# A change to a kernel

A Trainium2 kernel in Tile. Each change is traced through the code before it is run; then its result is given, and at the end why.

## The inputs

From the reference program:

~~~python
D_MODEL = 2048
BATCH = 1
SEQ = 128
DEPTH = 4
DEC_BATCH = 1
DEC_SEQ = 256
PAST_LEN = 128
GRID_W = 64
N_MIXERS = 3
HEAD_DIM = 128
EPS = 1e-6
NEG_INF = -1e30
ROPE_THETA = 10000.0
WIN_HEADS = D_MODEL // HEAD_DIM
WIN_KV_HEADS = WIN_HEADS // 4
WIN_WIDTH = WIN_HEADS * HEAD_DIM
WIN_KV_WIDTH = WIN_KV_HEADS * HEAD_DIM
WINDOW = 128
BLOCK = 128
NAT_HEADS = D_MODEL // HEAD_DIM
NAT_WIDTH = NAT_HEADS * HEAD_DIM
NAT_ROWS = 8
NAT_COLS = 16
NAT_QCOLS = 16
NAT_KCOLS = NAT_QCOLS + NAT_COLS
GMLP_WIDTH = 2 * D_MODEL
GMLP_GROUPS = 16
CHUNK = 128
kernel_name = 'hybrid_diffusion_prefix_step'
_drawn_inputs = setup_inputs
def setup_inputs(seed: int = 0) -> dict:
    key = jax.random.key(seed)
    ks = iter(jax.random.split(key, 32))
    nrm = lambda shape: jax.random.normal(next(ks), shape, jnp.float32)
    n_win, n_nat, n_gm = _n_of_kind(0), _n_of_kind(1), _n_of_kind(2)
    d = D_MODEL
    return {
        'x_prompt': nrm((BATCH, SEQ, d)),
        'x_sample': nrm((DEC_BATCH, DEC_SEQ, d)),
        'cache_win_k': nrm((DEC_BATCH, n_win, PAST_LEN, WIN_KV_HEADS, HEAD_DIM)),
        'cache_win_v': nrm((DEC_BATCH, n_win, PAST_LEN, WIN_KV_HEADS, HEAD_DIM)),
        'cache_nat_k': nrm((DEC_BATCH, n_nat, PAST_LEN, NAT_HEADS, HEAD_DIM)),
        'cache_nat_v': nrm((DEC_BATCH, n_nat, PAST_LEN, NAT_HEADS, HEAD_DIM)),
        'c': nrm((DEC_BATCH, d)),
        'c_ctx': nrm((d,)),
        'norm_g': 1.0 + 0.02 * nrm((DEPTH, d)),
        'w_ada': nrm((DEPTH, d, 3 * d)) * (0.2 * d ** -0.5),
        'b_ada': 0.02 * nrm((DEPTH, 3 * d)),
        'win_w_in': nrm((n_win, d, 2 * WIN_WIDTH + 2 * WIN_KV_WIDTH)) * d ** -0.5,
        'win_q_norm': 1.0 + 0.02 * nrm((n_win, HEAD_DIM)),
        'win_k_norm': 1.0 + 0.02 * nrm((n_win, HEAD_DIM)),
        'win_sink': nrm((n_win, WIN_HEADS)),
        'win_w_out': nrm((n_win, WIN_WIDTH, d)) * WIN_WIDTH ** -0.5,
        'nat_w_in': nrm((n_nat, d, 4 * NAT_WIDTH)) * d ** -0.5,
        'nat_q_norm': 1.0 + 0.02 * nrm((n_nat, HEAD_DIM)),
        'nat_k_norm': 1.0 + 0.02 * nrm((n_nat, HEAD_DIM)),
        'nat_rel_bias': 0.5 * nrm((n_nat, NAT_HEADS, 2 * NAT_ROWS - 1, 2 * NAT_COLS - 1)),
        'nat_w_out': nrm((n_nat, NAT_WIDTH, d)) * NAT_WIDTH ** -0.5,
        'gmlp_w_in': nrm((n_gm, d, 3 * GMLP_WIDTH)) * d ** -0.5,
        'gmlp_ln_g': 1.0 + 0.02 * nrm((n_gm, GMLP_WIDTH)),
        'gmlp_ln_b': 0.02 * nrm((n_gm, GMLP_WIDTH)),
        'gmlp_w_s': nrm((n_gm, GMLP_GROUPS, CHUNK, CHUNK)) * CHUNK ** -0.5,
        'gmlp_b_s': 1.0 + 0.02 * nrm((n_gm, GMLP_GROUPS, CHUNK)),
        'gmlp_w_out': nrm((n_gm, GMLP_WIDTH, d)) * GMLP_WIDTH ** -0.5,
    }
def setup_inputs(seed=0):
    import zlib
    import numpy as np
    out = dict(_drawn_inputs(seed))
    spreads = {}
    factors = {'cache_win_k': 8.0,
     'cache_win_v': 8.0,
     'cache_nat_k': 8.0,
     'cache_nat_v': 8.0,
     'norm_g': 2.816,
     'win_q_norm': 8.0,
     'win_k_norm': 2.699,
     'win_sink': 64.0,
     'win_w_out': 3.019,
     'nat_q_norm': 8.0,
     'nat_k_norm': 2.992,
     'nat_rel_bias': 8.0,
     'nat_w_out': 4.09,
     'gmlp_ln_g': 8.0,
     'gmlp_ln_b': 8.0,
     'gmlp_b_s': 8.0}
    for name, (base, spread) in spreads.items():
        noise = np.random.default_rng([zlib.crc32(name.encode()), seed]).standard_normal(out[name].shape)
        drawn = base * np.exp(spread * noise) if base else spread * noise
        out[name] = __import__('jax').numpy.asarray(drawn.astype(out[name].dtype))
    for name, factor in factors.items():
        out[name] = (out[name] * factor).astype(out[name].dtype)
    return out
~~~

## The kernel

This version passes the check below. Parts that the changes do not touch are left out, as marked.

~~~python
from itertools import chain
import concourse.bass as bass
import concourse.tile as tile
from concourse import mybir
from concourse.masks import make_identity
F32 = mybir.dt.float32
F32R = mybir.dt.float32r
BF16 = mybir.dt.bfloat16
AF = mybir.ActivationFunctionType
ALU = mybir.AluOpType
AX = mybir.AxisListType
P = 128
T = 384
D = 2048
EPS = 1e-6
NEG = -1e30
NR, NH, NL = 4, 3, 3
ADA_SLACK = 1.2
HEAD_GAP = (3, 4, 4, 3)
WO_AT = (5, 10)
MAIN_CP = (2, 3)
R_AT = (1, 3, 5, 6, 8, 9, 11, 12)
TAIL = 2
PE_ADA = {1: (4, 5, 6, 7), 2: (6, 7), 3: (6, 7)}
CUT = (4, 7, 10)
RD, PD = 5, 2
NPAIR, NXP = 9, 4
def _bcast(ap, axis, n):
    a = [list(x) for x in ap.ap]
    a.insert(axis, [0, n])
    return bass.AP(ap.tensor, ap.offset, a)
class Net:
    def __init__(self, tc, pool, psum, dram, a):
        self.tc, self.nc, self.a = tc, tc.nc, a
        self.pe_t = self.dve_t = self.act_t = self.slot_t = 0.0
        self.lr = {}
        def t(name, cols, dt=F32):
            return pool.tile([P, cols], dt, name=name, tag=name)
        self.pool, self.seq = pool, 0
        self.hH, self.hL = t("hH", 16 * T, F32R), t("hL", 16 * T, F32R)
        self.pm, self.px = list(range(NPAIR)), []
        self.xt = [None] * NXP
        self.raw = [t(f"raw{i}", 1024) for i in range(NR)]
        self.H = [t(f"H{i}", 1024, F32R) for i in range(NH)]
        self.L = [t(f"L{i}", 1024, F32R) for i in range(NL)]
        self.araw = [None, None]
        self.cbc = t("cbc", 2048)
        self.qT = t("qT", 2 * T, F32R)
        self.aux = t("aux", 1536)
        self.junk = t("junk", 1024, BF16)
        self.ident = t("ident", P)
        self.identR = t("identR", P, F32R)
        self.ones = t("ones", P)
        self.mask = t("mask", 256, F32R)
        self.sel = t("sel", 4)
        self.spad = t("spad", 64)
        self.sT = t("sT", 32)
        self.normg = t("normg", 64)
        self.bada = t("bada", 192)
        self.sink = t("sink", 32)
        self.gk, self.gq = t("gk", P), t("gq", P)
        self.ada = [t(f"ada{i}", 96) for i in range(2)]
        self.accA = t("accA", 32)
        self.Av = [t(f"Av{i}", 32) for i in range(2)]
        self.st = [t(f"st{i}", 12) for i in range(6)]
        self.st_i = 0
        self.sm = [t(f"sm{i}", 24) for i in range(2)]
        self.cqs = [t(f"cq{i}", 12) for i in range(4)]
        self.c12 = t("c12", 12)
        self.bn = t("bn", 3 * 8 * 6)
        self.mv = t("mv", 6)
        self.bk = [psum.tile([P, 512], F32, name=f"bk{i}", tag=f"bk{i}") for i in range(8)]
        self.srow = dram.tile([2, D], F32, name="srow", tag="srow")
        self.xs = dram.tile([P, 16 * T], F32, name="xs", tag="xs")
        self.misc = []
        self.headq, self.heads, self.head_gap = [], [], 99
        self.heads_done = 0
        self.convq, self.conv_limit, self.conv_done, self.burst = [], 0, 0, 1
        self.ada_half, self.ada_wait, self.ada_hold = -1, 0, False
        self.units, self.uw, self.ua, self.ur, self.nd, self.pos = [], 0, 0, 0, 0, 0
        self.r_done = self.r_bank = None
    @staticmethod
    def _n(ap):
        n = 1
        for s in ap.shape[1:]:
            n *= s
        return n
    def dma(self, out, in_):
        self.nc.sync.dma_start(out, in_)
    def _v(self, cost):
        self.dve_t = max(self.dve_t, self.slot_t) + cost
    def mm(self, out, lhsT, rhs, start, stop, **kw):
        self.pe_t += max(self._n(rhs) * (4 if rhs.dtype == F32 else 1), 128) / 2400 + 0.003
        self.nc.tensor.matmul(out, lhsT, rhs, start=start, stop=stop, **kw)
    def mm3(self, out, aH, aL, bH, bL, start, stop):
        self.mm(out, aH, bH, start, False)
        self.mm(out, aH, bL, False, False)
        self.mm(out, aL, bH, False, stop)
    def tr(self, out, in_):
        self.pe_t += 0.084
        self.nc.tensor.transpose(out, in_, self.ident)
    def vtt(self, out, in0, in1, op):
        self._v(self._n(out) / 960 + 0.07)
        self.nc.vector.tensor_tensor(out=out, in0=in0, in1=in1, op=op)
    def vts(self, out, in0, s1, s2, op0, op1=None):
        self._v(self._n(out) / 1920 + 0.13)
        if op1 is None:
            self.nc.vector.tensor_scalar(out=out, in0=in0, scalar1=s1, scalar2=None, op0=op0)
        else:
            self.nc.vector.tensor_scalar(out=out, in0=in0, scalar1=s1, scalar2=s2, op0=op0, op1=op1)
    def vstt(self, out, in0, s, in1, op0, op1):
        self._v(self._n(out) / 960 + 0.13)
        self.nc.vector.scalar_tensor_tensor(out=out, in0=in0, scalar=s, in1=in1, op0=op0, op1=op1)
    def vttr(self, out, in0, in1, op0, op1, scalar, acc):
        self._v(self._n(out) / 960 + 0.13)
        self.nc.vector.tensor_tensor_reduce(out=out, in0=in0, in1=in1, op0=op0, op1=op1, scale=1.0,
                                            scalar=scalar, accum_out=acc)
    def vcopy(self, out, in_):
        self._v(self._n(out) / 960 + 0.07)
        self.nc.vector.tensor_copy(out, in_)
    def vmax(self, out, in_):
        self._v(self._n(in_) / 960 + 0.07)
        self.nc.vector.tensor_reduce(out=out, in_=in_, op=ALU.max, axis=AX.X)
    def act(self, out, in_, f=AF.Copy, **kw):
        self.act_t = max(self.act_t, self.slot_t) + self._n(in_) / 1190 + (0.25 if kw else 0.1)
        self.nc.scalar.activation(out, in_, f, **kw)
    def ev(self, out, in_):
        if self.act_t <= self.dve_t:
            self.act(out, in_)
        else:
            self.vcopy(out, in_)
    def split(self, h, l, src):
        self.act(h, src)
        self.vtt(l, src, h.bitcast(F32), ALU.subtract)
    def pow(self, out, in_):
        n = self._n(out)
        self.nc.gpsimd.tensor_tensor(out=out, in0=in_, in1=self.c12[:, :n], op=ALU.pow)
    def new(self, tag, cols, dt=F32):
        self.seq += 1
        return self.pool.tile([P, cols], dt, name=f"{tag}_{self.seq}", tag=tag)
    def palloc(self, pref="m", dt=F32):
        for p in ((self.px, self.pm) if pref == "x" else (self.pm, self.px)):
            if p:
                i = p.pop(0)
                return i, self.new(f"pair{i}", 1536, dt)
        raise RuntimeError("no pair free")
    def prel(self, pr):
        i = pr[0]
        (self.pm if i < NPAIR else self.px).append(i)
    def scratch(self):
        a, b, c, d = (self.new(n, 896) for n in ("Pt", "PH", "PTH", "PLT"))
        self.S, self.rbc = d[:, :T], d[:, T:2 * T]
        self.sqs, self.diag = (b[:, :T], c[:, 512:896]), b[:, T:2 * T]
        self.htmp = [a[:, :T], a[:, T:2 * T], b[:, :T]]
        self.arow = c[:, :256]
    def xc(self, b):
        return self.xt[b // 4][:, b % 4 * T:(b % 4 + 1) * T]
    def stat(self):
        self.st_i = (self.st_i + 1) % len(self.st)
        return self.st[self.st_i]
    def gbank(self):
        self.g_i = (self.g_i + 1) % len(self.gl)
        if self.gl[self.g_i] == self.r_bank:
            self.g_i = (self.g_i + 1) % len(self.gl)
        return self.bk[self.gl[self.g_i]]
    def abank(self):
        self.a_i = (self.a_i + 1) % len(self.al)
        return self.bk[self.al[self.a_i]]
    def banks(self, g, a):
        self.gl, self.al, self.g_i, self.a_i = g, a, -1, -1
    def start_stream(self, units):
        self.units = units
        self.idx, cnt = [], {"w": 0, "a": 0}
        for k, _ in units:
            k = "a" if k == "a" else "w"
            self.idx.append(cnt[k])
            cnt[k] += 1
        self.at = {q: [i for i, (k, _) in enumerate(units) if k == q] for q in "war"}
        self.freed, self.a_used = [False] * cnt["w"], 0
        self.at_a, self.a_last = {}, {}
        self.prepped = 0
    def a_place(self, n):
        if n < 64:
            n = n % 12
            return (f"pair{n}", 1536) if n < 8 else (("araw0", "araw1", "ck", "cv")[n - 8], 1024)
        n %= 11
        return (f"pair{n}", 1536) if n < 9 else (("ck", "cv")[n - 9], 1024)
    def slot(self, i):
        return self.at_a[i][:, :1024] if self.units[i][0] == "a" else self.raw[self.idx[i] % NR]
    def dma_upto(self, n):
        while self.nd <= n and self.nd < len(self.units):
            k, m = self.units[self.nd][0], self.idx[self.nd]
            if k != "a" and m >= NR and not self.freed[m - NR]:
                break
            if k == "a":
                tag, cols = self.a_place(m)
                if self.a_last.get(tag, -1) >= self.a_used:
                    break
                self.a_last[tag] = m
                self.at_a[self.nd] = self.new(tag, cols)
            self.dma(self.slot(self.nd), self.units[self.nd][1])
            self.nd += 1
    def prep(self, upto):
        while self.prepped <= upto and self.prepped < len(self.at["w"]):
            j = self.at["w"][self.prepped]
            if self.nd <= j:
                self.dma_upto(j)
            if self.nd <= j:
                return
            w = self.prepped
            self.split(self.H[w % NH], self.L[w % NL], self.slot(j))
            self.lr[w] = self.dve_t
            self.freed[self.idx[j]] = True
            self.prepped += 1
    def ahead(self, w):
        ws = self.at["w"]
        self.dma_upto(ws[min(w + RD, len(ws) - 1)])
    def take(self, pd=PD):
        w = self.uw
        self.uw += 1
        self.pos = self.at["w"][w] + 1
        self.slot_t = self.pe_t
        self.ahead(w)
        self.prep(w + pd)
        assert self.prepped > w
        self.ahead(w)
        self.pe_t = max(self.pe_t, self.lr[w])
        return self.H[w % NH], self.L[w % NL]
    def take_raw(self, k):
        n = self.ua if k == "a" else self.ur
        i = self.at[k][n]
        self.ahead(self.prepped - 1)
        self.dma_upto(i)
        assert self.nd > i
        if k == "a":
            self.ua += 1
        else:
            self.ur += 1
        return i, self.slot(i)
    def raw_done(self, i):
        if self.units[i][0] == "a":
            self.a_used += 1
        else:
            self.freed[self.idx[i]] = True
    def bg(self):
        self.step_r()
        self.step_heads()
        if max(self.dve_t, self.act_t) < self.pe_t + 2:
            self.step_misc()
        self.step_conv()
        self.step_ada()
    def step_misc(self):
        for g in list(self.misc):
            try:
                next(g)
            except StopIteration:
                self.misc.remove(g)
    def spawn(self, g):
        try:
            next(g)
        except StopIteration:
            return
        self.misc.append(g)
    def step_heads(self):
        self.head_gap += 1
        for g in list(self.heads):
            try:
                next(g)
            except StopIteration:
                self.heads.remove(g)
                self.heads_done += 1
        if self.headq and self.head_gap >= HEAD_GAP[self.ada_layer] and self.headq[0][0]():
            g = self.headq.pop(0)[1]()
            next(g)
            self.heads.append(g)
            self.head_gap = 0
    def step_conv(self, burst=0):
        n, burst = 0, burst or self.burst
        while self.convq and n < burst and self.conv_done < self.conv_limit:
            ready, src = self.convq[0]
            if not ready():
                return
            self.convq.pop(0)
            c = self.conv_done % 16
            self.split(self.hH[:, c * T:(c + 1) * T], self.hL[:, c * T:(c + 1) * T], src())
            self.conv_done += 1
            n += 1
    def force(self, what, cond):
        n = 0
        while not cond():
            n += 1
            assert n < 400, what
            self.step_heads()
            self.step_misc()
            if what == "conv":
                self.step_conv(8)
    @staticmethod
    def dve_chunks(l):
        return 16 - 2 * len(PE_ADA[l]) - (2 * len(MAIN_CP) if l == 1 else 0)
    def ada_plan(self):
        self.aseq = []
        segs = [(0, 2)] + [(l, p) for l in (1, 2, 3) for p in range(3)]
        for s, (l, p) in enumerate(segs):
            if p == 2:
                nbs = [32 + c for c in range(16)]
            else:
                nbs = [part * 16 + c for c in range(8 * p, 8 * p + 8) for part in range(2) if c < self.dve_chunks(l)]
            for n, half in enumerate((0, 1) if s % 2 == 0 else (1, 0)):
                self.aseq += [(l, p, nb, i, half, n) for i, nb in enumerate(nbs)]
        self.ada_at = self.ada_dma = 0
    def ada_fetch(self):
        while self.ada_dma < min(self.ada_at + 2, len(self.aseq)):
            l, _, nb, _, half, _ = self.aseq[self.ada_dma]
            self.araw[self.ada_dma % 2] = self.new(f"araw{self.ada_dma % 2}", 1024)
            self.dma(self.araw[self.ada_dma % 2], self.a["w_adaT"][l, nb, half])
            self.ada_dma += 1
    def ada_one(self):
        l, p, nb, i, half, second = self.aseq[self.ada_at]
        if half != self.ada_half:
            self.ada_half = half
            for cond in range(2):
                self.dma(self.cbc[:, cond * 1024:(cond + 1) * 1024],
                         self.srow[cond:cond + 1, half * 1024:(half + 1) * 1024].to_broadcast([P, 1024]))
            self.ada_wait = 1
            return
        r = self.araw[self.ada_at % 2]
        for cond in range(2):
            acc = self.accA[:, cond * 16 + i:cond * 16 + i + 1]
            if second:
                init, out = acc, self.ada[l % 2][:, cond * 48 + nb:cond * 48 + nb + 1]
            else:
                init, out = self.bada[:, l * 48 + nb:l * 48 + nb + 1], acc
            self.vttr(self.junk, r, self.cbc[:, cond * 1024:(cond + 1) * 1024], ALU.mult, ALU.add, init, out)
        self.ada_at += 1
    def step_ada(self):
        if self.ada_at >= len(self.aseq) or self.ada_hold:
            return
        self.ada_fetch()
        if self.ada_wait > 0:
            self.ada_wait -= 1
            return
        l, p = self.aseq[self.ada_at][:2]
        if l > self.ada_layer + 1 or (self.ada_layer == 0 and (l, p) == (1, 2)):
            return
        if self.dve_t + 2.4 <= self.pe_t + ADA_SLACK:
            self.ada_one()
    def ada_need(self, l, p):
        while self.ada_at < len(self.aseq) and self.aseq[self.ada_at][:2] <= (l, p):
            self.ada_fetch()
            self.ada_one()
    def mod(self, l, p, cond, c):
        col = cond * 48 + p * 16 + c
        return self.ada[l % 2][:, col:col + 1]
    def make_A(self, l, c0=0, n=16):
        ada = self.ada[l % 2].rearrange("p (c m) -> p c m", c=2)
        av = self.Av[l % 2].rearrange("p (c m) -> p c m", c=2)
        g = _bcast(self.normg[:, l * 16 + c0:l * 16 + c0 + n], 1, 2)
        self.vstt(av[:, :, c0:c0 + n], ada[:, :, 16 + c0:16 + c0 + n], 1.0, g, ALU.add, ALU.mult)
    def setup(self):
        nc, a = self.nc, self.a
        self.scratch()
        craw, th = self.arow[:, :32], self.arow[:, 32:64]
        self.dma(craw, a["cT"])
        for i in range(NXP):
            self.xt[i] = self.new(f"pair{NPAIR + i}", 1536)
            self.dma(self.xt[i], a["xT"][:, i * 1536:(i + 1) * 1536])
        self.dma_upto(10)
        nc.scalar.dma_start(self.sel, a["sel"])
        self.act(th, craw, AF.Tanh, scale=0.5)
        make_identity(nc, self.ident)
        nc.vector.memset(self.ones, 1.0)
        nc.vector.memset(self.c12, -0.5)
        self.vstt(th, th, 1.0, craw, ALU.add, ALU.mult)
        self.vts(self.sT, th, 0.5, None, ALU.mult)
        self.pad_s()
        nc.scalar.dma_start(self.normg, a["normg"])
        nc.scalar.dma_start(self.bada, a["bada"])
    def pad_s(self):
        self.nc.vector.memset(self.spad, 0.0)
        self.vcopy(self.spad.rearrange("p (k m) -> p k m", m=32)[:, :, 0:2],
                   self.sT[:, :4].rearrange("p (k m) -> p k m", m=2))
    def setup2(self, step):
        crow, rtmp = self.cbc, self.aux
        if step == 0:
            self.dma(crow[0:2, :], self.a["crow"])
            self.dma(self.sink, bass.AP(self.a["sink"].tensor, 0, [[0, P], [1, 32]]))
            self.act(self.identR, self.ident)
        elif step < 3:
            r = crow[0:2, (step - 1) * 1024:step * 1024]
            self.act(rtmp[0:2, :1024], r, AF.Tanh, scale=0.5)
            self.vstt(rtmp[0:2, :1024], rtmp[0:2, :1024], 1.0, r, ALU.add, ALU.mult)
            self.vts(r, rtmp[0:2, :1024], 0.5, None, ALU.mult)
        elif step == 3:
            self.dma(self.srow, crow[0:2, :])
    def ssq(self, b, last):
        if b == 0:
            self.act(self.S, self.xc(b), AF.Square)
        else:
            self.sq = self.sqs[b % 2]
            self.act(self.sq, self.xc(b), AF.Square)
            if not last:
                self.vtt(self.S, self.S, self.sq, ALU.add)
    def rstd1(self, bank):
        st, st2 = self.stat(), self.stat()
        for n, src in enumerate((self.S, self.sq)):
            for t in range(3):
                self.mm(bank[:, t:t + 1], src[:, t * P:(t + 1) * P], self.ones[:, 0:1], n + t == 0, n + t == 3,
                        skip_group_check=True)
        self.vts(st[:, :3], bank[:, :3], 1.0 / D, EPS, ALU.mult, ALU.add)
        self.pow(st2[:, :3], st[:, :3])
        self.rst = st2
    def rstd2(self, bank):
        for t in range(3):
            d = self.diag[:, t * P:(t + 1) * P]
            self.vts(d, self.ident, self.rst[:, t:t + 1], None, ALU.mult)
            self.mm(bank[:, t * P:(t + 1) * P], self.ones, d, t == 0, t == 2, skip_group_check=True)
        self.act(self.rbc, bank[:, :T])
        self.rbank = bank
    def h_step(self, l, c, p):
        if c is not None:
            tmp = self.htmp[c % 3]
            self.vtt(tmp, self.xc(c), self.rbc if c > 1 else self.rbank[:, :T], ALU.mult)
            av = self.Av[l % 2]
            parts = [(lo, hi, av[:, k * 16 + c:k * 16 + c + 1], self.mod(l, 0, k, c)) for k, lo, hi in ((0, 0, P), (1, P, T))]
            if c % 2 == 0:
                for lo, hi, s, b in parts:
                    self.vts(tmp[:, lo:hi], tmp[:, lo:hi], s, b, ALU.mult, ALU.add)
        if p is not None:
            h = self.hH[:, p * T:(p + 1) * T]
            self.act(h, self.htmp[p % 3])
        if c is not None and c % 2:
            for lo, hi, s, b in parts:
                self.act(tmp[:, lo:hi], tmp[:, lo:hi], AF.Identity, scale=s, bias=b)
        if p is not None:
            self.vtt(self.hL[:, p * T:(p + 1) * T], self.htmp[p % 3], h.bitcast(F32), ALU.subtract)
    def h_ahead(self, l, load=None):
        self.ada_hold = True
        def step(c):
            if c == 8 and self.dve_chunks(l) > 8:
                self.ada_need(l, 1)
                self.make_A(l, 8, self.dve_chunks(l) - 8)
            if c <= 16:
                self.h_step(l, c if c < 16 else None, c - 1 if c else None)
        for c in range(3):
            step(c)
        def pre(j):
            if j in (1, 3):
                self.outs(j // 2)
            if j == 3 and load:
                load()
            step(2 * j + 3)
            step(2 * j + 4)
            if j == 6:
                self.ada_hold = False
            if j == 7:
                self.px = list(range(NPAIR, NPAIR + NXP))
        return pre
    def a_unit(self, bank, H, L, c0, start, stop):
        for j in range(8):
            c = c0 + j
            hh, hl = self.hH[:, c * T:(c + 1) * T], self.hL[:, c * T:(c + 1) * T]
            w = slice(j * P, (j + 1) * P)
            self.mm(bank[:, :T], H[:, w], hh, start and j == 0, False)
            self.mm(bank[:, :T], H[:, w], hl, False, False)
            self.mm(bank[:, :T], L[:, w], hh, False, stop and j == 7)
    def b_unit(self, bk3, H, L, k):
        for j in range(2):
            c = 2 * k + j
            w = slice(j * 512, (j + 1) * 512)
            for t in range(3):
                o = c * T + t * P
                self.mm3(bk3[t], self.hH[:, o:o + P], self.hL[:, o:o + P], H[:, w], L[:, w], c == 0, c == 15)
    def a_blocks(self, n, last=False):
        banks = [self.gbank() for _ in range(n)]
        for p in range(2):
            for i in range(n):
                H, L = self.take()
                self.a_unit(banks[i], H, L, p * 8, p == 0, p == 1)
                if p == 0:
                    if last and i == n - 1:
                        self.conv_limit, self.burst = 8, 4
                    self.bg()
                else:
                    yield banks[i]
    def b_block(self, pre=None):
        bk3 = [self.gbank() for _ in range(3)]
        for k in range(8):
            H, L = self.take()
            if pre:
                pre(k)
            self.b_unit(bk3, H, L, k)
            if k < 7:
                self.bg()
        return bk3
    def x_load(self, l, b):
        i = NPAIR + b // 4
        if b % 4 == 0:
            self.force("xpair", lambda: i in self.px)
            self.px.remove(i)
            self.xt[b // 4] = self.new(f"pair{i}", 1536)
        src = self.a["xT"] if l == 0 else self.xs
        self.dma(self.xc(b), src[:, b * T:(b + 1) * T])
    def w_out(self, l, parts, pairs):
        last = l == 3
        lag = []
        def store(b):
            self.dma((self.a["y"] if last else self.xs)[:, b * T:(b + 1) * T], self.xc(b))
        def flush():
            for b in lag:
                if b < 15 or last:
                    store(b)
                if not last:
                    self.ssq(b, b == 15)
            lag.clear()
        banks = self.bk[4:6]
        def units(n0, n1):
            for n in range(n0, n1):
                c, u = divmod(n, 8)
                self.pe_ada_unit(banks[c], u, *self.take_raw("a"))
                if n == 7:
                    self.act(self.arow, banks[0][:, :256])
        for b in range(3):
            self.x_load(l, b)
        for p in range(parts):
# ... lines 525 to 531 left out
            for b in range(16):
                H, L = self.take()
# ... lines 534 to 557 left out
        if not last:
# ... lines 559 to 564 left out
            def outs(c):
                self.pe_ada_out(l + 1, PE_ADA[l + 1][c - 2], banks[c])
                if c == 0:
                    self.act(self.arow, banks[1][:, :256])
            self.outs = outs
    def squares(self, pr, st, lo, hi):
        for i in range(lo, hi):
            self.act(self.junk[:, :P], pr[:, i * P:(i + 1) * P], AF.Square, accum_out=st[:, i:i + 1])
    def rope(self, X, C, S):
        ti = self.palloc("x")
        tmp = ti[1][:, :512]
        xv = X.rearrange("p (h a b f) -> p h a b f", h=4, a=2, b=2)
        tv = tmp.rearrange("p (h a b f) -> p h a b f", h=4, a=2, b=2)
        sv = S.rearrange("p (a b f) -> p a b f", a=2, b=2)
        for b in range(2):
            self.vtt(tv[:, :, :, b, :], xv[:, :, :, 1 - b, :], _bcast(sv[:, :, b, :], 1, 4), ALU.mult)
        x3 = X.rearrange("p (h d) -> p h d", h=4)
        self.vtt(x3, x3, _bcast(C, 1, 4), ALU.mult)
        self.vtt(X, X, tmp, ALU.add)
        self.prel(ti)
    def evac3(self, bk3, pr):
        for t in range(3):
            self.act(pr[:, t * 512:(t + 1) * 512], bk3[t])
    def k_gen(self, kind, li, grp, pi):
# ... lines 589 to 598 left out
        for t in range(3):
# ... lines 600 to 603 left out
            else:
                X = pr[:, t * 512:(t + 1) * 512]
# ... lines 606 to 644 left out
        lo, hi, ri = self.palloc("m", F32R), self.palloc("m", F32R), self.palloc("x")
# ... lines 646 to 650 left out
        def gen():
            self.split(H[:, :512], L[:, :512], raw)
            grp["v"] = (hi, lo)
            yield
            dst = self.a["new_nat_v"] if kind == "nat" else self.a["new_win_v"][li]
            n = grp["n"] * 512 if kind == "nat" else 0
            self.dma(dst[:, n:n + 512], raw)
            self.prel(ri)
# ... lines 659 to 685 left out
        bank, pr = self.abank(), grp["q"][1]
# ... lines 687 to 727 left out
        for t, lo, hi, src in seg:
# ... lines 729 to 740 left out
        for t, lo, hi, _ in seg:
# ... lines 742 to 755 left out
        for lo, hi, b in ((0, 512, b0), (512, 896, b1[:, :T])):
            self.split(pt[0][:, lo:hi], pt[1][:, lo:hi], b)
        yield
        bank = self.abank()
# ... lines 760 to 773 left out
    def bias_load(self, h):
        rb = self.a["relb"]
        bt = self.aux[:, (h % 2) * 768:(h % 2) * 768 + 768].rearrange("p (t k) -> p t k", t=2)
        for t in range(2):
            for r in range(2):
                rq = 2 * t + r
                self.dma(bt[64 * r:64 * r + 64, t, :256], rb[h, :, (7 - rq) * 64:(11 - rq) * 64])
    def z_blocks(self, h, n=1, last=False):
        for bank in self.a_blocks(n, last):
            if h % 4 == 0:
                self.zp.append(self.palloc())
            z = self.zz(h)
            self.act(z, bank[:, :T], AF.Tanh, scale=0.5)
            self.vstt(z, z, 1.0, bank[:, :T], ALU.add, ALU.mult)
            h += 1
            self.zdone = h
            self.bg()
    def zz(self, h):
        return self.zp[h // 4][1][:, (h % 4) * T:(h % 4 + 1) * T]
# ... lines 793 to 828 left out
    def tables(self, kind):
        t = self.tb[1]
        self.act(self.mask, t[:, 512:768])
        if kind == "win":
            for i in range(4):
                v = self.aux[:, i * 256:(i + 1) * 256].rearrange("p (t d) -> p t d", t=2)
                self.vtt(v, v, _bcast(t[:, i * P:(i + 1) * P], 1, 2), ALU.mult)
        self.prel(self.tb)
    def attn_layer(self, l, kind, li):
# ... lines 838 to 840 left out
        def kb(bk3, grp):
            pi = self.palloc("x")
            self.evac3(bk3, pi[1])
            self.spawn(self.k_gen(kind, li, grp, pi))
        def qb(bk3, grp):
            self.px.sort()
            pi = self.palloc("x")
            self.evac3(bk3, pi[1])
            self.spawn(self.q_gen(kind, li, grp, pi))
        def queue(grp, kvg):
            for i in range(4):
                h = grp["n"] * 4 + i
                def ready(h=h):
                    ok = "q" in grp and "k" in kvg and "v" in kvg and self.zdone >= h + (l == 3)
                    if ok and "cache" not in kvg:
                        if "asked" not in kvg and self.heads_done == h:
                            kvg["asked"] = True
                            self.spawn(self.cache_gen(kind, li if kind == "win" else h // 4, kvg))
                        return False
                    return ok
                self.headq.append((ready, lambda h=h: self.head(kind, li, h, grp, kvg, self.zz)))
        def load():
            self.tables_load(kind, li)
        grps = [{"n": g, "cq": self.cqs[g]} for g in range(4)]
# ... lines 865 to 921 left out
        def loads(nb):
            self.dma(lng, bass.AP(a["lng"].tensor, nb * 512, [[0, P], [1, 512]]))
            self.dma(lnb, bass.AP(a["lnb"].tensor, nb * 512, [[0, P], [1, 512]]))
        def loads2(nb):
            self.dma(wsb, a["wsT"][:, nb * 256:(nb + 1) * 256])
            self.dma(bsb, bass.AP(a["bs"].tensor, nb * 256, [[0, P], [1, 256]]))
# ... lines 928 to 944 left out
        def norm_gen(nb):
            pr = vp[nb][1]
            for t in range(3):
                v = pr[:, t * 512:(t + 1) * 512]
                self.vts(v, v, self.mv[:, 2 * t:2 * t + 1], st2[:, t:t + 1], ALU.subtract, ALU.mult)
                self.vtt(v, v, lng, ALU.mult)
                self.vtt(v, v, lnb, ALU.add)
                yield
            if nb < 7:
                loads(nb + 1)
# ... lines 955 to 999 left out
    def pe_ada_unit(self, bank, u, i, r):
        pad = self.spad.rearrange("p (k m) -> p k m", k=2)
        for j in range(2):
            kc = 2 * u + j
            w = self.sT[:, 2 * kc:2 * kc + 2] if u else pad[:, j, :]
            for part in range(2):
                g = 2 * j + part
                self.pe_t -= 0.32
                self.mm(bank[32 * g:32 * g + (2 if u else 32), :256], w, r[:, j * 512 + part * 256:j * 512 + part * 256 + 256],
                        u == 0, u == 7, tile_position=(0, 32 * g))
        self.raw_done(i)
    def pe_ada_mm(self, bank, between=None):
        for u in range(8):
            self.pe_ada_unit(bank, u, *self.take_raw("a"))
            if between:
                between(u)
        self.act(self.arow, bank[:, :256])
    def pe_ada_out(self, l, cp, small):
        for k in range(2):
            self.mm(small[:, 256 + k * 4:260 + k * 4], self.arow[:, k * P:(k + 1) * P], self.sel, True, True)
        out = self.ada[l % 2].rearrange("p (c a k) -> p c a k", c=2, a=3)[:, :, 0:2, 2 * cp:2 * cp + 2]
        bb = self.bada[:, l * 48:l * 48 + 48].rearrange("p (a k) -> p a k", a=3)[:, 0:2, 2 * cp:2 * cp + 2]
        for cond in range(2):
            self.vtt(out[:, cond], small[:, 256:264].rearrange("p (k a c) -> p c a k", c=2, a=2)[:, cond], bb, ALU.add)
        self.make_A(l, 2 * cp, 2)
# ... lines 1025 to 1043 left out
    def startup(self):
        kb, vb, sb = self.bk[0:3], self.bk[3:6], self.bk[6:8]
# ... lines 1046 to 1049 left out
        def groups(cp):
            for bk3 in (kb, vb):
                H, L = self.take(0)
                for j in range(2):
                    c = 2 * cp + j
                    w = slice(j * 512, (j + 1) * 512)
                    for t in range(3):
                        o = c * T + t * P
                        self.mm3(bk3[t], self.hH[:, o:o + P], self.hL[:, o:o + P], H[:, w], L[:, w], c == 0, c == 15)
                        yield
        def gate(cp, banks):
            H, L = self.take(0)
# ... lines 1062 to 1074 left out
        def steps(it, n=16):
            for _ in range(n):
                next(it, None)
# ... lines 1078 to 1123 left out
    def gate_gen(self):
        for h in range(4):
            z, pi = self.zz(h), self.palloc("x")
            th = pi[1][:, :T]
            self.act(th, z, AF.Tanh, scale=0.5)
            self.vstt(z, th, 1.0, z, ALU.add, ALU.mult)
            self.prel(pi)
            self.zdone = h + 1
            yield
    def plan(self):
        a, u = self.a, []
        self.r_cps, late, ends = list(MAIN_CP), [], []
# ... lines 1136 to 1151 left out
        for l in range(4):
            if l in (0, 3):
                li = l // 3
                B = lambda nb: [a["win_B"][li, nb, k] for k in range(8)]
# ... lines 1156 to 1177 left out
            elif l == 1:
                B = lambda nb: [a["nat_B"][nb, k] for k in range(8)]
# ... lines 1180 to 1192 left out
        for end, t in reversed(list(zip(ends, late))):
# ... lines 1194 to 1196 left out
    def run(self):
        self.ada_layer = 0
        self.plan()
        self.setup()
        for l in range(4):
            self.ada_layer = l
            if l:
                self.ada_need(l, 0)
                self.make_A(l, 0, min(8, self.dve_chunks(l)))
            if l in (0, 3):
                self.attn_layer(l, "win", l // 3)
            elif l == 1:
                self.attn_layer(l, "nat", 0)
            else:
                self.gmlp_layer(l)
def _tileA(w):
    k, n = w.shape
    return w.reshape(k // 1024, 8, P, n // P, P).transpose(0, 3, 2, 1, 4).reshape(k // 1024, n // P, P, 1024)
def _tileB(w):
    k, n = w.shape
    return w.reshape(k // 256, 2, P, n // 512, 512).transpose(3, 0, 2, 1, 4).reshape(n // 512, k // 256, P, 1024)
def _arrays(inp):
    import numpy as np
    f = {k: np.asarray(v) for k, v in inp.items()}
    o = {}
    x = np.concatenate([f["x_prompt"][0], f["x_sample"][0]], axis=0)
# ... lines 1223 to 1233 left out
    gq, gk = f["win_q_norm"], f["win_k_norm"]
    sw = lambda g: g.reshape(2, 2, 2, 32)[:, :, ::-1].reshape(2, P)
    win = np.stack([gq, sw(gq), gk, sw(gk)], axis=1).reshape(1, 1024)
    o["gvec"] = np.concatenate([win, f["nat_k_norm"].reshape(1, P), f["nat_q_norm"].reshape(1, P)], axis=1)
# ... lines 1238 to 1245 left out
    tok = np.arange(256)
    inv = (np.float32(10000.0) ** (-np.arange(32, dtype=np.float32) / np.float32(32))).astype(np.float32)
    ang = np.stack([(tok // 64).astype(np.float32)[:, None] * inv, (tok % 64).astype(np.float32)[:, None] * inv], axis=1)
    cos = np.cos(ang.astype(np.float64)).astype(np.float32)
    sin = np.sin(ang.astype(np.float64)).astype(np.float32)
    C = np.stack([cos, cos], axis=2).reshape(2, P, P)
    S = np.stack([-sin, sin], axis=2).reshape(2, P, P)
# ... lines 1253 to 1255 left out
    o["ck_win"] = ckw.transpose(0, 3, 2, 1).reshape(2, P, 512)
    o["cv_win"] = cvw.reshape(2, P, 512)
    ckn, cvn = f["cache_nat_k"][0, 0], f["cache_nat_v"][0, 0]
    o["ck_nat"] = ckn.reshape(P, 4, 4, P).transpose(1, 3, 2, 0).reshape(4, P, 512)
    o["cv_nat"] = cvn.reshape(P, 4, 512).transpose(1, 0, 2)
    rb = f["nat_rel_bias"][0]
    pad = np.zeros((16, 15, 127), np.float32)
    pad[:, :, 48:79] = rb
    win = np.lib.stride_tricks.sliding_window_view(pad, 64, axis=2)[:, :, ::-1]
    o["relb"] = win.transpose(0, 2, 1, 3).reshape(16, 64, 960)
    ww = f["win_w_in"]
    o["win_B"] = np.stack([_tileB(w[:, :3072]) for w in ww])
    o["win_G"] = _tileB(ww[0][:, 3072:3584])[0]
    o["win_Z0"], o["win_Z1"] = _tileA(ww[0][:, 3584:]), _tileA(ww[1][:, 3072:])
    o["win_O"] = np.stack([_tileA(w) for w in f["win_w_out"]])
    wn = f["nat_w_in"][0]
    o["nat_B"] = _tileB(wn[:, :6144])
    o["nat_Z"] = _tileA(wn[:, 6144:])
    o["nat_O"] = _tileA(f["nat_w_out"][0])
    wg = f["gmlp_w_in"][0]
    o["gm_U"] = _tileA(wg[:, :4096])
    o["gm_V"] = _tileB(wg[:, 4096:8192])
    o["gm_Z"] = _tileA(wg[:, 8192:])
    o["gm_O"] = _tileA(f["gmlp_w_out"][0])
    o["lng"], o["lnb"] = f["gmlp_ln_g"], f["gmlp_ln_b"]
    o["wsT"] = f["gmlp_w_s"][0].transpose(2, 0, 1).reshape(P, 2048)
    o["bs"] = f["gmlp_b_s"].reshape(1, 2048)
    return {k: np.ascontiguousarray(v) for k, v in o.items()}
_OUTS = {"y": (P, 16 * T), "new_win_k": (2, P, 512), "new_win_v": (2, P, 512),
         "new_nat_k": (P, 2048), "new_nat_v": (P, 2048)}
def build(shapes):
    import concourse.bacc as bacc
    nc = bacc.Bacc("TRN2", target_bir_lowering=False, num_devices=1, dynamic_dma_scratch_size=1024)
    a = {}
    for n, s in shapes.items():
        a[n] = nc.dram_tensor("i_" + n, s, F32, kind="ExternalInput").ap()
    for n, s in _OUTS.items():
        a[n] = nc.dram_tensor("o_" + n, s, F32, kind="ExternalOutput").ap()
    with tile.TileContext(nc) as tc:
        with tc.tile_pool(name="sb", bufs=1) as pool, \
                tc.tile_pool(name="ps", bufs=1, space=bass.MemoryType.PSUM) as psum, \
                tc.tile_pool(name="dr", bufs=1, space=bass.MemoryType.DRAM) as dram, \
                tc.manual_schedule():
            net = Net(tc, pool, psum, dram, a)
            net.run()
    return nc, net
def kernel(**inputs):
    from concourse.bass_utils import run_bass_kernel_spmd
    arrays = _arrays(inputs)
    nc, _ = build({n: v.shape for n, v in arrays.items()})
    r = run_bass_kernel_spmd(nc, [{"i_" + n: v for n, v in arrays.items()}], core_ids=[0]).results[0]
    y = r["o_y"].reshape(P, 16, T).transpose(1, 0, 2).reshape(D, T).T
    return (y[None, :P].copy(), y[None, P:].copy(),
            r["o_new_win_k"].transpose(0, 1, 2).reshape(1, 2, P, 4, P),
            r["o_new_win_v"].reshape(1, 2, P, 4, P),
            r["o_new_nat_k"].reshape(1, 1, P, 16, P),
            r["o_new_nat_v"].reshape(1, 1, P, 16, P))
~~~

## The check

Each version is built for the chip and then run in the instruction-level simulator with its race detector on. The run must end, and the outputs must be finite and agree with the reference within bounds. A version can fail by a data race, a semaphore race, a deadlock, NaN or inf, wrong values, a read of memory that it has not written, or a refusal by the build. The simulator fills memory that was never written with NaN and refuses most reads of bytes that still belong to an earlier tile. Tile gives a tile its slot at its first write; tiles of one tag take their slots in the order in which the code first writes them, while other ready work may be reordered; a deadlock over slots is found when the kernel is built. The race detector takes semaphore waits and drains, with what follows from them, as order. Queue order serves between TensorE's matmuls and transposes, except in the row-tile case below; on another engine it does not order a compute instruction's write after an earlier compute instruction's read, whatever the distance. It also counts as data races, when nothing orders them, two engines on one PSUM bank and 32-partition quadrant, reads included; two matmuls from different row tiles of one tiling mode into one bank and quadrant; and two Pool instructions in which different Q7 cores both read or both write the same 16 partitions, the cores being counted from each operand's start partition. A wait on an engine's compute instruction covers its earlier compute instructions. Most reads of SBUF or PSUM bytes last written under another tensor's name are refused, padding included.

## Change 1, to the kernel above

~~~diff
--- before.py
+++ after.py
@@ -1,3 +1,5 @@
+import heapq
+import re
 from itertools import chain
 import concourse.bass as bass
 import concourse.tile as tile
@@ -29,9 +31,229 @@
     a = [list(x) for x in ap.ap]
     a.insert(axis, [0, n])
     return bass.AP(ap.tensor, ap.offset, a)
+class _Eng:
+    def __init__(self, rec, name):
+        self._r, self._n = rec, name
+    def __getattr__(self, op):
+        return lambda *a, **k: self._r.add(self._n, op, a, k)
+class Rec:
+    GRAIN = 8
+    OUTS = ("out", "accum_out")
+    def __init__(self, nc):
+        self.real, self.ops, self.bytes = nc, [], {}
+        for e in ("tensor", "vector", "scalar", "gpsimd", "sync"):
+            setattr(self, e, _Eng(self, e))
+        self.wr, self.rd, self.bank, self.main = {}, {}, {}, None
+    @staticmethod
+    def span(ap):
+        if not hasattr(ap, "tensor"):
+            ap = ap[:, :]
+        name = re.match(r"[A-Za-z]+\d*", ap.tensor.name).group()
+        p = [[int(v) for v in x] for x in ap.ap]
+        if name in ("i", "o"):
+            return None
+        if name in ("xs", "srow"):
+            return name, 0, 8
+        lo = int(ap.offset) % max(p[0][0], 1)
+        hi = lo + sum(s * (n - 1) for s, n in p[1:] if s > 0) + 1
+        return name, lo, hi
+    @staticmethod
+    def cols(ap):
+        n = 1
+        for s in ap.shape[1:]:
+            n *= s
+        return n
+    def cost(self, e, op, a, k):
+        n = self.cols(a[0] if a else k["out"])
+        if e == "tensor":
+            if op == "transpose":
+                d = 84 if a[0].dtype == F32R else 109
+            elif "tile_position" in k:
+                d = 128
+            elif a[2].dtype == F32R:
+                d = max((n + 32) / 2.4, 112)
+            else:
+                d = max(4 * (n + 16) / 2.4, 224)
+            return d, d + 190
+        if e == "vector":
+            if op == "tensor_tensor_reduce":
+                return n / 0.96 + 250, n / 0.96 + 330
+            if op in ("tensor_tensor", "tensor_copy", "bn_stats", "tensor_reduce"):
+                m = self.cols(k.get("in_", a[1] if len(a) > 1 else None)) if op == "tensor_reduce" else 512 if op == "bn_stats" else n
+                d = m / 0.96 + 72
+            elif op == "scalar_tensor_tensor":
+                d = n / 0.96 + (129 if hasattr(k["scalar"], "ap") else 70)
+            elif op == "tensor_scalar":
+                d = n / 1.92 + 190
+            else:
+                d = n / 0.96 + 90
+            return d, d + 90
+        if e == "scalar":
+            if op == "dma_start":
+                return 400, 2600
+            d = n / 1.2 + 97 + (75 if hasattr(k.get("scale"), "ap") or hasattr(k.get("bias"), "ap") else 0)
+            d += 95 if "accum_out" in k else 0
+            return d, d + 115
+        if e == "gpsimd":
+            return 650 + 140 * n, 750 + 140 * n
+        return 330, 2100
+    def dma_bytes(self, a):
+        n = 1
+        for s in a[0].shape:
+            n *= s
+        return n * 4
+    def add(self, e, op, a, k):
+        i = len(self.ops)
+        w = [k[x] for x in self.OUTS if x in k] + ([a[0]] if a else [])
+        r = [v for x, v in k.items() if x not in self.OUTS] + list(a[1:])
+        w = [self.span(x) for x in w]
+        r = [self.span(x) for x in r if hasattr(x, "ap") or hasattr(x, "tensor")]
+        data, order = set(), set()
+        G = self.GRAIN
+        for s in r:
+            if s:
+                for g in range(s[1] // G, (s[2] - 1) // G + 1):
+                    x = self.wr.get((s[0], g))
+                    if x is not None:
+                        data.add(x)
+        for s in w:
+            if s:
+                for g in range(s[1] // G, (s[2] - 1) // G + 1):
+                    x = self.wr.get((s[0], g))
+                    if x is not None:
+                        (order if self.ops[x][0] == e == "tensor" else data).add(x)
+                    for x in self.rd.get((s[0], g), ()):
+                        (order if self.ops[x][0] == e else data).add(x)
+                if s[0][:2] == "bk" and e == "tensor":
+                    x = self.bank.get(s[0])
+                    if x is not None:
+                        order.add(x)
+                    self.bank[s[0]] = i
+        if e == "tensor" and any(s and s[0] in ("hH", "hL") for s in r):
+            if self.main is not None:
+                order.add(self.main)
+            self.main = i
+        self.ops.append((e, op, a, k))
+        for s in r:
+            if s:
+                for g in range(s[1] // G, (s[2] - 1) // G + 1):
+                    self.rd.setdefault((s[0], g), []).append(i)
+        for s in w:
+            if s:
+                for g in range(s[1] // G, (s[2] - 1) // G + 1):
+                    self.wr[s[0], g] = i
+                    self.rd[s[0], g] = []
+        if not hasattr(self, "dep"):
+            self.dep, self.dur, self.lat, self.eng, self.load = [], [], [], [], []
+        order -= data
+        self.dep.append([(x, True) for x in data] + [(x, False) for x in order])
+        d, l = self.cost(e, op, a, k)
+        self.dur.append(d)
+        self.lat.append(l)
+        self.eng.append("tensor vector scalar gpsimd sync".split().index(e))
+        self.load.append(self.dma_bytes(a) / 395.0 if op == "dma_start" else 0)
+    SEM = 45
+    def ready_at(self, i, start, done, margin=0):
+        t, e = 0.0, self.eng[i]
+        for x, data in self.dep[i]:
+            v = start[x] + 1
+            if data:
+                v = done[x] + (35 if self.eng[x] == e else self.SEM if e else self.SEM + margin)
+            if v > t:
+                t = v
+        return t
+    def in_order(self):
+        n = len(self.ops)
+        free, dma = [0.0] * 5, 0.0
+        start, done = [0.0] * n, [0.0] * n
+        for i in range(n):
+            e = self.eng[i]
+            t = max(free[e], self.ready_at(i, start, done))
+            start[i] = t
+            free[e] = t + self.dur[i]
+            if self.load[i]:
+                dma = max(dma, t + 700) + self.load[i]
+                done[i] = max(dma + 1300, t + self.lat[i])
+            else:
+                done[i] = t + self.lat[i]
+        return start, done
+    def due(self, start):
+        n = len(self.ops)
+        late = [1e12] * n
+        for i in range(n - 1, -1, -1):
+            if self.eng[i] == 0:
+                late[i] = start[i]
+            for x, data in self.dep[i]:
+                v = late[i] - (self.lat[x] + self.load[x] + self.SEM if data else 0)
+                if v < late[x]:
+                    late[x] = v
+        return late
+    MARGIN = 250
+    def schedule(self, late):
+        n = len(self.ops)
+        succ, left = [[] for _ in range(n)], [0] * n
+        for i in range(n):
+            left[i] = len(self.dep[i])
+            for x, _ in self.dep[i]:
+                succ[x].append(i)
+        start, done = [0.0] * n, [0.0] * n
+        free, dma = [0.0] * 5, 0.0
+        wait, ready = [[] for _ in range(5)], [[] for _ in range(5)]
+        key = [float(i) if self.eng[i] == 0 else late[i] for i in range(n)]
+        for i in range(n):
+            if not left[i]:
+                heapq.heappush(wait[self.eng[i]], (0.0, i))
+        count = 0
+        while count < n:
+            best, be = None, None
+            for e in range(5):
+                if ready[e]:
+                    t = free[e]
+                elif wait[e]:
+                    t = max(free[e], wait[e][0][0])
+                else:
+                    continue
+                if best is None or t < best:
+                    best, be = t, e
+            e, t = be, best
+            while wait[e] and wait[e][0][0] <= t:
+                i = heapq.heappop(wait[e])[1]
+                heapq.heappush(ready[e], (key[i], i))
+            i = ready[e][0][1]
+            if e in (1, 2) and wait[e]:
+                end, hold = t + self.dur[i], None
+                for est, j in wait[e]:
+                    if est < end and late[j] < end and late[j] < late[i] and (hold is None or est < hold):
+                        hold = est
+                if hold is not None:
+                    free[e] = hold
+                    continue
+            heapq.heappop(ready[e])
+            start[i] = t
+            free[e] = t + self.dur[i]
+            if self.load[i]:
+                dma = max(dma, t + 700) + self.load[i]
+                done[i] = max(dma + 1300, t + self.lat[i])
+            else:
+                done[i] = t + self.lat[i]
+            count += 1
+            for s in succ[i]:
+                left[s] -= 1
+                if not left[s]:
+                    heapq.heappush(wait[self.eng[s]], (self.ready_at(s, start, done, self.MARGIN), s))
+        return start, done
+    def order(self, passes=3):
+        start, done = self.in_order()
+        for _ in range(passes):
+            start, done = self.schedule(self.due(start))
+        return sorted(range(len(self.ops)), key=lambda i: (start[i], i))
+    def emit(self):
+        for i in self.order():
+            e, op, a, k = self.ops[i]
+            getattr(getattr(self.real, e), op)(*a, **k)
 class Net:
     def __init__(self, tc, pool, psum, dram, a):
-        self.tc, self.nc, self.a = tc, tc.nc, a
+        self.tc, self.nc, self.a = tc, Rec(tc.nc), a
         self.pe_t = self.dve_t = self.act_t = self.slot_t = 0.0
         self.lr = {}
         def t(name, cols, dt=F32):
@@ -367,7 +589,7 @@
         self.dma_upto(10)
         nc.scalar.dma_start(self.sel, a["sel"])
         self.act(th, craw, AF.Tanh, scale=0.5)
-        make_identity(nc, self.ident)
+        make_identity(nc.real, self.ident)
         nc.vector.memset(self.ones, 1.0)
         nc.vector.memset(self.c12, -0.5)
         self.vstt(th, th, 1.0, craw, ALU.add, ALU.mult)
@@ -1298,6 +1520,7 @@
                 tc.manual_schedule():
             net = Net(tc, pool, psum, dram, a)
             net.run()
+            net.nc.emit()
     return nc, net
 def kernel(**inputs):
     from concourse.bass_utils import run_bass_kernel_spmd
~~~

### Trace

1. Hunks in order.
   - Imports of `heapq` and `re`.
   - New `_Eng` and `Rec`: each engine call is recorded, given edges by column spans, re-timed by a model, and emitted in the new order.
   - `self.nc` becomes `Rec(tc.nc)`, so every SBUF, PSUM and DRAM access of `Net` goes through it.
   - `make_identity(nc.real, self.ident)` is issued directly.
   - `net.nc.emit()` runs inside the Tile context.
   - No tile shape, tag or bank changes. Only order changes.

2. Is `ident` written before its first read? `make_identity` issues on the real object during `setup`, and every recorded instruction follows at `emit()`. The first reader is recorded, so the identity precedes it in program order and Tile adds the wait. `sel`, `ones` and `c12` are recorded writes, so their readers get an edge through `self.wr`.

3. Do names collapse correctly? `re.match(r"[A-Za-z]+\d*", ...)` turns `pair3_17` into `pair3`, `Pt_9` into `Pt`, `bk4` into `bk4`, and `i_xT` into `i`. Successive tiles of one tag therefore share a key, which orders accesses to the same columns across generations. Inputs are never written and outputs are never read back, so returning `None` for them loses nothing. `xs` and `srow` use span 0..8 for every access, which orders any reader after any earlier writer.

4. Is the column span right? For `bank[32*g:...,:256]` the offset is 32·g·512 and modulo 512 it is 0, so the span is 0..256 for all quadrants, which is wide. For `zz(3)` it is 1152..1536, granules 144 to 191. Strided views run to the largest element. No printed access pattern has a negative step. Partitions are ignored, which only adds edges.

5. Are edges complete for overlapping columns? A read gets the last writer. A write gets the last writer and all readers since, then clears the list. Two writers in one granule are chained, so the earlier one is reached through the later one. An order edge gives `start[x] + 1`, a data edge a later time, so the final sort by `(start[i], i)` respects every recorded edge.

6. PSUM accumulation. The Trainium skill's PSUM page says a `first_mm` clears the bits of the bank over the written quadrants. Could a moved start break an open group? `self.bank[s[0]] = i` chains every TensorE write to one bank in recorded order, so starts and continuations keep their sequence. Reads by ACT and DVE are edges too, and Tile serialises engines in a bank. Values survive.

7. Operand legality: `emit` replays the same `op, a, k` on the same engine, so no operand changes. `cost` uses `a[0]` or `k["out"]`; the printed calls supply one of them. Left-out calls cannot be checked here.

8. Slots of reused tags. Does an edge exist between all accesses of an old tile and the first write of its successor? The edges go only by granule: `for g in range(s[1] // G, ...)`. Creating a tile through `new(tag, ...)` records nothing. With `bufs=1`, a successor whose first write names columns the old tile does not use has no edge to that tile.

9. Trace a px pair. `rope` takes `ti = self.palloc("x")` and touches only `ti[1][:, :512]`; the v path's `raw` is also 512 columns by `H[:, :512], L[:, :512], raw`; `gate_gen` uses only `[:, :T]`. After `prel` the pair returns to `px`. Later `x_load` makes `self.xt[b // 4] = self.new(f"pair{i}", 1536)` and loads `xc(b)`: b=0 touches 0..384, b=1 384..768, b=2 768..1152, b=3 1152..1536. For b=2 and b=3 the last recorded users are those of an older full-width tile such as `evac3`'s `pr`. The 512-column tile between is invisible to them.

10. Can these loads really move up? In layer 0 the source is `a["xT"]`, which has span `None`; in later layers it is `xs`, whose writes precede by a layer. In `schedule`, sync is not in `if e in (1, 2)`, so it issues any load as soon as it is ready and the queue is free. A sync DMA occupies 330 ns in the model, while weight loads wait for `raw` slots that are freed as the units are consumed. Idle queue time is therefore plentiful, and a late due time does not hold a ready load back. A load recorded at `w_out` can be emitted as soon as the older `pr` columns are finished.

11. Consequence. Suppose pair 10 had generation A (`pr`, 1536 wide), B (`rope` temporary, 0..512), then C (the x tile). The b=2 DMA for C has edges to A only, so its start can precede B's first write. Then C takes the slot first. B's first write must wait for C's release, and C is released only after all its accesses, including the b=0 load at 0..384, which has edges to B, and the `w_out` arithmetic behind the heads that need B. B waits on C and C waits on B. If B was already written but not fully read, the DMA holds the sync queue until B ends, which also stalls later weight loads that TensorE may need.

12. Does anything close this? `force("xpair", lambda: i in self.px)` is a record-time condition only. `prel` adds no edge either. `a_last`/`a_used` likewise act only while recording. Other tags are milder: `raw`, `H`, `L`, `hH` and `hL` are single tiles for the whole kernel, and the `araw` loads printed in `ada_fetch` cover all 1024 columns. The a-units write `[:, :1024]` of a pair and can overtake accesses at 1024..1536 in the same way.

13. Left-out parts (`w_out`, `attn_layer`, `q_gen`, `k_gen`, `startup`) fix which pair gets which generation. The printed `rope`, `gate_gen` and `x_load` suffice to show narrow tiles and separate column loads on the same four px tags.

14. Weighing. Values, PSUM groups and operands stay ordered by steps 5 to 7. The fault found is the missing whole-tile edge between generations of one tag. Tile finds a slot cycle when the kernel is built, so it would be met before any wrong read. The exact pair sequence is not fully visible, so some chance of passing remains. The forecast is a deadlock over slots, with the hoisted `x_load` of b=2 or b=3 as the likeliest place.

Verdict before the run: it deadlocks (chance of passing: 36 in 100).

### Result

The version deadlocked.

~~~text
DeadlockException: Deadlock detected!
Tile pair11_198_324 (needed by I-1479, InstDMACopy from kernel.py::253) is waiting for a slot of tag 'pair11' of pool 'sb' (bufs=1); all of that tag's slots are held by pair11_96_222.
If the tiles on a line above must be live at the same time, raise bufs= for their tag or give some of them another tag.
  line 1528, in kernel: nc, _ = build({n: v.shape for n, v in arrays.items()})
  line 1516, in build: with tile.TileContext(nc) as tc:
~~~

## Trying a fix

Steps 8 and 11 found it: `pair11_198_324` is a later generation, its slot held by `pair11_96_222`, and I-1479 is the copy emitted too early. A repair must order every access of an old tile before any of its successor; `add` serves all tags at once.

~~~diff
--- before.py
+++ after.py
@@ -45,4 +45,5 @@
             setattr(self, e, _Eng(self, e))
         self.wr, self.rd, self.bank, self.main = {}, {}, {}, None
+        self.gen = {}
     @staticmethod
     def span(ap):
@@ -50,4 +51,5 @@
             ap = ap[:, :]
         name = re.match(r"[A-Za-z]+\d*", ap.tensor.name).group()
+        full = re.match(r"[A-Za-z]+\d*(_\d+)?", ap.tensor.name).group()
         p = [[int(v) for v in x] for x in ap.ap]
         if name in ("i", "o"):
@@ -57,5 +59,5 @@
         lo = int(ap.offset) % max(p[0][0], 1)
         hi = lo + sum(s * (n - 1) for s, n in p[1:] if s > 0) + 1
-        return name, lo, hi
+        return name, lo, hi, full
     @staticmethod
     def cols(ap):
@@ -110,4 +112,17 @@
         r = [self.span(x) for x in r if hasattr(x, "ap") or hasattr(x, "tensor")]
         data, order = set(), set()
+        for s in w + r:
+            if s and len(s) == 4:
+                g = self.gen.get(s[0])
+                if g is None:
+                    g = self.gen[s[0]] = [s[3], None, []]
+                elif g[0] != s[3]:
+                    data.update(g[2])
+                    g = self.gen[s[0]] = [s[3], i, []]
+                if g[1] is not None:
+                    order.add(g[1])
+                g[2].append(i)
+        data.discard(i)
+        order.discard(i)
         G = self.GRAIN
         for s in r:
~~~

The first recorded access of a new generation now waits for all accesses of the old one, and the rest follow that access, so no successor can take a held slot. All edges point backward in the recording, so the scheduler stays acyclic. The space total is unchanged. The risk is a second fault that the deadlock hid, such as a conflict between left-out accesses that the column spans miss. Chance of passing: 82 in 100.

The patched version passed the check.

The run confirms that tile edges in `add` clear the slot deadlock, as step 8 implied; the patched version was not run on a chip. The run does not show which load was hoisted. The patch cures the fault and covers every SBUF and PSUM tag whose accesses are recorded. It gives up the early loads into an old tile's unused columns, which the tag's one slot cannot serve while the old tile holds it. It also puts a successor's first recorded access ahead of its others, slightly more order than a slot needs.

## Why change 1 failed

The rule comes from the check's text and `bufs=1`: a tag's next tile gets its slot at its first write, so the earlier tile's accesses have to come before that write. Before change 1, calls went out in the order the code wrote them, with `prel` ahead of the next `palloc` or `x_load`; that protected the slots.

On a chip. The build stops while the instructions are being ordered, so no program exists and nothing reaches a chip.

The trace in hindsight. The forecast of a deadlock was right. Step 8 decided it: edges go "only by granule".

Step 11 is false in "Suppose pair 10" with "The b=2 DMA": `NPAIR + b // 4` gives pair9 for b=2. Step 14's "hoisted `x_load` of b=2 or b=3" fails likewise: an `x_load` into pair11 has b=8 to 11, so columns from 768 up mean b=10 or 11. That the copy was an `x_load` at all is likely, not shown, since left-out code may load such a pair too.

Step 11's main case, "C takes the slot first", is the reverse of the message, where the older tile holds the slot. Its second case came closer but was called only a stall.

Step 9 leaves to left-out lines which columns of its pair `raw` takes, and the order of generations in step 11 was a supposition. Step 12's second risk, `[:, :1024]` loads overtaking accesses at columns 1024..1536, is closed in the patched version by the same tile edges.

To carry over. When a change reorders recorded instructions by column-span dependencies, check that the first write to each new tile also comes after every access to the earlier tile whose slot it takes, including accesses to columns the new write does not touch. With `bufs=1` that is the previous tile of the tag.
